# A change to a kernel

A Trainium2 kernel in raw Bass. Each change is traced through the code before it is run; then its result is given, and at the end why.

## The inputs

From the reference program:

~~~python
D_MODEL = 1024
BATCH = 1
SEQ = 256
DEPTH = 2
ATT_HEADS = 8
ATT_HEAD_DIM = 64
ATT_WIDTH = ATT_HEADS * ATT_HEAD_DIM
MOBA_BLOCK = 256
MOBA_TOPK = 3
MOBA_Q_CHUNK = 32
RET_HEADS = 4
RET_HEAD_DIM = 128
RET_WIDTH = RET_HEADS * RET_HEAD_DIM
RET_CHUNK = 128
ROPE_BASE = 10000.0
IN_PROJ_WIDTH = 3 * ATT_WIDTH + 4 * RET_WIDTH
D_FF = 2816
N_EXPERTS = 8
TOP_K = 2
EXPERT_D_FF = 2816
MOE_GROUP = 128
EPS = 1e-6
HEAD_DIM = 64
BLOCK_Q = 128
ROPE_THETA = 10000.0
GRID_W = 64
N_EVEN = (DEPTH + 1) // 2
N_ODD = DEPTH // 2
GMLP_GROUPS = 8
GMLP_GROUP_DIM = 64
GMLP_CHUNK = 128
GMLP_WIDTH = GMLP_GROUPS * GMLP_GROUP_DIM
DIFF_HEADS = 4
DIFF_D = 64
DIFF_V = 2 * DIFF_D
MLA_HEADS = 8
MLA_Q_RANK = 256
MLA_KV_RANK = 128
MLA_NOPE = 64
MLA_ROPE = 32
MLA_V = 64
GQA_Q_HEADS = 8
GQA_KV_HEADS = 2
GQA_GROUP = GQA_Q_HEADS // GQA_KV_HEADS
GQA_DIM = 64
EVEN_IN = 2 * GMLP_WIDTH + 2 * DIFF_HEADS * 2 * DIFF_D + DIFF_HEADS * DIFF_V
EVEN_OUT = GMLP_WIDTH + DIFF_HEADS * DIFF_V
def setup_inputs(seed=0):
    out = dict(first_inputs(seed))
    for name, value in second_inputs(seed + 1).items():
        if name != "x":
            out[name + "_2"] = value
    return out
def setup_inputs(seed=0):
    import zlib
    import numpy as np
    out = dict(_drawn_inputs(seed))
    spreads = {}
    factors = {'ret_out_g': 3.069,
     'ffn1_norm_2': 5.212,
     'ffn2_norm_2': 6.627,
     'ev_norm_2': 3.275,
     'ev_sgu_norm_2': 8.0,
     'ev_b_s_2': 7.55,
     'ev_q_norm_2': 8.0,
     'ev_k_norm_2': 8.0,
     'ev_lam_q1_2': 57.346,
     'ev_lam_k1_2': 56.753,
     'ev_lam_q2_2': 8.0,
     'ev_lam_k2_2': 5.119,
     'ev_sub_norm_2': 23.388,
     'od_norm_2': 8.0,
     'od_cq_norm_2': 8.0,
     'od_ckv_norm_2': 8.0,
     'od_mla_q_norm_2': 8.0,
     'od_mla_k_norm_2': 8.0,
     'od_gqa_q_norm_2': 8.0,
     'od_gqa_k_norm_2': 8.0}
    for name, (base, spread) in spreads.items():
        noise = np.random.default_rng([zlib.crc32(name.encode()), seed]).standard_normal(out[name].shape)
        drawn = base * np.exp(spread * noise) if base else spread * noise
        out[name] = __import__('jax').numpy.asarray(drawn.astype(out[name].dtype))
    for name, factor in factors.items():
        out[name] = (out[name] * factor).astype(out[name].dtype)
    return out
~~~

## The kernel

This version passes the check below. Parts that the changes do not touch are left out, as marked.

~~~python
import numpy as np
import concourse.bass as bass
import concourse.mybir as mybir
from concourse.alu_op_type import AluOpType as ALU
F32 = mybir.dt.float32
F32R = mybir.dt.float32r
BF16 = mybir.dt.bfloat16
U32 = mybir.dt.uint32
ACTF = mybir.ActivationFunctionType
AX = mybir.AxisListType
ds = bass.ds
P = 128
S = 256
NT = S // P
D = 1024
KD = D // P
FF = 2816
STEP_F = 256
STEPS = FF // STEP_F
NE = 8
SLAB = 512
RAW, SPL = 12, 6
UNITS_GU, UNITS_D = 4, 2
# ... lines 24 to 37 stand in the diff
TABLES = {"ident": P, "causal": P, "decay": 4 * S, "ret_cos": NT * 64, "ret_sin": NT * 64,
          "diff_cos": NT * 32, "diff_sin": NT * 32, "mla_cos": NT * 16, "mla_sin": NT * 16,
          "gqa_cos": NT * 32, "gqa_sin": NT * 32, "iota8": NE,
          "iota": P, "before": P}
COLUMNS = [("norm_mix_g", 16), ("norm_ffn_g", 16), ("ffn1_norm_2", 16), ("ffn2_norm_2", 16),
           ("ev_norm_2", 8), ("od_norm_2", 8), ("att_out_g", 8), ("ret_out_g", 8),
           ("ev_b_s_2", 8), ("ev_sub_norm_2", 1), ("od_cq_norm_2", 2), ("od_ckv_norm_2", 1)]
# ... lines 45 to 47 left out
class Engine:
    def __init__(self, nc, queue, name):
        self.q, self.sem, self.count, self.seen = queue, nc.alloc_semaphore(name), 0, {}
    def need(self, *marks):
        for sem, value in marks:
            if self.seen.get(sem.name, 0) < value:
                self.q.wait_ge(sem, value)
                self.seen[sem.name] = value
    def did(self, ins):
        ins.then_inc(self.sem, 1)
        self.count += 1
        return (self.sem, self.count)
    def run(self, marks, op, *args, **kw):
        self.need(*marks)
        return self.did(op(*args, **kw))
def program(nc, io, out):
    sp, act, pe, dve = nc.sync, nc.scalar, nc.tensor, nc.vector
    SP, ACT, PE, DVE = (Engine(nc, q, n) for q, n in
                        ((sp, "sp_count"), (act, "act_count"), (pe, "pe_count"), (dve, "dve_count")))
# ... lines 67 to 69 left out
    def over(name, shape, base, skip=0, dt=F32):
        return nc.alloc_sbuf_tensor_at(name, shape, dt, offset=base + skip)
# ... lines 72 to 79 left out
    xn = sb("xn", [P, NT, D])
    at_xn = nc.sbuf_base - 8192
    aT = [sb("aT_hi", [P, KD, S], F32R), sb("aT_lo", [P, KD, S], F32R)]
    at = nc.sbuf_base
    at_aT = at - 16384
    proj = sb("proj", [P, NT, 3584])
    at_proj = at
    at = nc.sbuf_base
    qkT = sb("qkT", [P, 16, S])
    at_qkT = at
    at = nc.sbuf_base
    probs = sb("probs", [P, 2, NT * S])
    at_probs = at
# ... lines 93 to 97 left out
    acc_sum = [over(f"acc_sum{i}", [P, SLAB], at_rows + 2048 * i) for i in range(2)]
    c_row = over("c_row", [1, D], at_xn)
    small = sb("small", [P, 256])
    c_cols = sb("c_cols", [P, KD])
    gain_cols = sb("gain_cols", [P, 16])
    mod_cols = sb("mod_cols", [P, 32])
    zeros = sb("zeros", [1, SLAB], BF16)
    ones = sb("ones", [1, P])
    bias_cols = sb("bias_cols", [P, 32])
    ada_cols = sb("ada_cols", [P, 32])
# ... lines 108 to 120 stand in the diff
    k_full = over("k_full", [P, NT, 768], at_gates)
    probs_d = over("probs_d", [P, 4, NT * S], at_gates)
    gqa_tmp = over("gqa_tmp", [P, 2048], at_gates)
    mla_tmp = [over(f"mla_tmp{t}", [P, 512], at_proj, 4 * (3584 * t + 2976)) for t in range(NT)]
    mla_qT = [over(f"mla_qT{i}", [P, 4, S], at_aT, 8192 * i) for i in range(2)]
    mla_sq = [over(f"mla_sq{i}", [P, 1024], at_aT, 8192 * i + 4096) for i in range(2)]
    oaT = [over("oaT_hi", [P, 4, S], at_qkT, 0, F32R), over("oaT_lo", [P, 4, S], at_qkT, 4096, F32R)]
    codesT = [over("codesT_hi", [P, 3, S], at_qkT, 0, F32R), over("codesT_lo", [P, 3, S], at_qkT, 3072, F32R)]
    expert_w = sb("expert_w", [P, 2 * NE + 2])
    top_idx = sb("top_idx", [P, NT, 8], U32)
    router = sb("router_sb", [P, KD, NE])
    router_g = sb("router_g", [P, KD, NE])
    router_b = sb("router_b", [P, NE])
    xn_split = [over("xn_hi", [P, NT, D], at_proj, 8192, F32R), over("xn_lo", [P, NT, D], at_proj, 16384, F32R)]
    onehot = over("onehot", [P, NT, 2, P], at_proj, 24576, F32R)
    onehotT = over("onehotT", [P, 2 * NT * P], at_proj, 26624, F32R)
    x_pair = over("x_pair", [P, KD, 2 * P], at_probs)
    ysum = over("ysum", [P, NT, D], at_qkT)
    y_split = [[over(f"y{z}_{part}", [P, D], (at_proj, at_xn)[z], 4096 * i, F32R) for i, part in enumerate(("hi", "lo"))]
# ... lines 140 to 155 left out
    psum = [nc.alloc_psum_tensor(f"bank{i}", [P, 512], F32) for i in range(8)]
# ... lines 157 to 175 left out
    ident = table("ident")
    small_used = [0]
    def tiny(n):
        if small_used[0] + n > 256:
            small_used[0] = 0
        a = small[:, small_used[0]:small_used[0] + n]
        small_used[0] += n
# ... lines 183 to 189 stand in the diff
    def raw_of(u):
        return split_raw[u] if u < len(split_raw) else u + ACC_UNITS
    def accs_before(u):
        return RAW_KINDS[:raw_of(u)].count("a")
    def split_end(u):
        return raw_of(u) + 1
    def load(*parts):
        u, lap = st["load"], st["sp_lap"]
        st["load"] += 1
        slot = u % RAW
        if u >= RAW:
            sp.wait_ge(lo_done, u - RAW + 1 + 12 * lap)
# ... lines 202 to 212 stand in the diff
        n = st["acc"]
        st["acc"] += 1
        r, i, j = acc_raw[n], n // 4, n % 4
        acc = acc_sum[i % 2]
        if j == 0:
            close_accs(i - 1)
        dve.wait_ge(raw_full[r % RAW], 32 * (r // RAW + 1))
        for kk in range(2):
            k = 2 * j + kk
            src, c = raw[r % RAW][:, kk * SLAB:(kk + 1) * SLAB], c_cols[:, k:k + 1]
# ... lines 223 to 225 left out
            else:
                DVE.need(acc_mark[0])
                ins = dve.scalar_tensor_tensor(out=acc[:, :], in0=src, scalar=c, in1=acc[:, :], op0=ALU.mult, op1=ALU.add)
                if kk:
                    ins.then_inc(lo_done, 1)
                    m = (lo_done, r + 1)
# ... lines 232 to 234 left out
        if j == 3:
            acc_waiting.append((i, m))
    acc_mark = [()]
    def split_one():
# ... lines 239 to 243 left out
        if u >= SPL:
            act.wait_ge(unit_free, u - SPL + 1 + 12 * lap)
        act.activation(hi[u % SPL][:, :], raw[r % RAW][:, :], ACTF.Copy).then_inc(hi_done, 1)
        dve.wait_ge(hi_done, u + 1 + 12 * lap)
        dve.tensor_tensor(lo[u % SPL][:, :], raw[r % RAW][:, :], hi[u % SPL][:, :].bitcast(F32),
                          ALU.subtract).then_inc(lo_done, 1)
    def acc_to(n):
        while st["acc"] < n:
            acc_one()
    def split_ahead():
        split_to(st["use"] + SPL - 1)
    def split_to(n):
        while st["split"] < min(n, total):
            split_one()
    def unit(u, k=2, width=512):
        return [s[u % SPL][:, 0:k * width].rearrange("p (k n) -> p k n", k=k) for s in (hi, lo)]
    def passes(bank, left, right, first, last):
        for n, (a, b) in enumerate(((0, 0), (0, 1), (1, 0))):
            ins = pe.matmul(bank, left[a], right[b], start=first and n == 0, stop=last and n == 2)
        return ins
    def proj_load(w, c0, width, kd=KD):
# ... lines 265 to 267 left out
    bank_mark = [()] * 8
    def slab(width, evacuate, turned=None, kd=KD, left=aT):
# ... lines 270 to 272 left out
        for t in range(NT):
            PE.need(*bank_mark[t])
            for j in range(n_units):
                if t == 0:
                    pe.wait_ge(lo_done, split_end(u + j))
# ... lines 278 to 286 left out
                if t == NT - 1:
                    ins.then_inc(unit_free, 1)
# ... lines 289 to 293 left out
        bank_mark[1] = evacuate(1, psum[1][:, 0:width], (unit_free, u + n_units))
    def slab_by_unit(width, evacuate, banks, hook, left=aT, kd=KD, marks=(), ahead=lambda j: None):
# ... lines 296 to 299 left out
        for j in range(n_units):
            pe.wait_ge(lo_done, split_end(u + j))
# ... lines 302 to 311 left out
            ins.then_inc(unit_free, 1)
# ... lines 313 to 326 left out
        half, kp = i // 2, i % 2
        w = unit(u + i)
        for kk in range(2):
# ... lines 330 to 333 left out
    def out_first(left, marks, hook):
# ... lines 335 to 337 left out
        for i in range(4):
            pe.wait_ge(lo_done, split_end(u + i))
            out_unit(u, i, 0, left, True, False)
            out_unit(u, i, 1, left, True, False).then_inc(unit_free, 1)
# ... lines 342 to 345 left out
    def out_second(left, marks, between=lambda: None, gate=None, inside=lambda i: None, ahead=3):
        u = st["use"]
        split_to(u + 4)
        for i in range(4):
            PE.need(*marks[0:2 * (i + 1)])
            pe.wait_ge(lo_done, split_end(u + i))
# ... lines 352 to 356 left out
        for half in range(2):
            bank_mark[4 + half] = gated_add(0, half, psum[4 + half][:, :], (mark00, mark01)[half], gate)
        for i in range(4):
            out_unit(u, i, 1, left, False, True).then_inc(unit_free, 1)
# ... lines 361 to 376 left out
    def pe_gate_up(t, u, g, lap, turned=None):
        if g > 0:
            pe.wait_ge(ffn["ev"].hid, 2 * (g - 1) + t + 1 + 4 * lap)
        for j in range(UNITS_GU):
            if t == 0:
                pe.wait_ge(lo_done, split_end(u + j) + 12 * lap)
# ... lines 383 to 391 left out
            if t == 1:
                ins.then_inc(unit_free, 1)
        if t == 0:
            ins.then_inc(ffn["ev"].gu, 1)
    def silu_mul(t, u_end, g, lap, weight, scale=None):
        if t == 0:
            act.wait_ge(ffn["ev"].gu, g + 1 + 2 * lap)
        else:
            act.wait_ge(unit_free, u_end + 12 * lap)
        if g > 0:
            act.wait_ge(ffn["ev"].hid, 2 * (g - 1) + t + 1 + 4 * lap)
        act.activation(silu_g[:, t, :], psum[t][:, 0:STEP_F], ACTF.Silu,
                       scale=scale(t) if scale else 1.0).then_inc(ffn["ev"].silu, 1)
# ... lines 405 to 424 left out
    def hidT_split(u_before, g, lap):
        act.wait_ge(ffn["ev"].turned, g + 1 + 2 * lap)
        act.wait_ge(unit_free, u_before + 12 * lap)
        act.activation(hidT[0][:, :], psum[2][:, :], ACTF.Copy).then_inc(ffn["ev"].hi, 1)
        dve.wait_ge(ffn["ev"].hi, g + 1 + 2 * lap)
        dve.tensor_tensor(hidT[1][:, :], psum[2][:, :], hidT[0][:, :].bitcast(F32),
                          ALU.subtract).then_inc(ffn["ev"].lo, 1)
    def pe_down(u, g, lap):
        pe.wait_ge(ffn["ev"].lo, g + 1 + 2 * lap)
        for f in range(2):
            pe.wait_ge(lo_done, split_end(u + f) + 12 * lap)
# ... lines 436 to 441 left out
            ins.then_inc(unit_free, 1)
    def pe_down_tile(u, t, last):
        for f in range(2):
            if t == 0:
                pe.wait_ge(lo_done, split_end(u + f))
# ... lines 447 to 451 left out
            if t == 1:
                ins.then_inc(unit_free, 1)
        return ins
    def last_turn(g, t):
        bank = psum[(2, 0)[t]]
# ... lines 457 to 466 left out
        act.activation(dst[0], src, ACTF.Copy).then_inc(ffn["ev"].hi, 1)
        dve.wait_ge(ffn["ev"].hi, g + 1)
        dve.tensor_tensor(dst[1], src, dst[0].bitcast(F32), ALU.subtract).then_inc(ffn["ev"].lo, 1)
        return (ffn["ev"].lo, g + 1)
    def pe_downs_last(u, g, end):
        pe.wait_ge(ffn["ev"].lo, g)
        pe_down_tile(u, 0, False)
        ready = [last_turn(g, 0)]
# ... lines 475 to 511 left out
    def ffn_steps(turned=None, weight=None, scale=None, final=False, aside=None, dense=False):
        begin, end = aside or (lambda *n: None, lambda *n: None)
        g0, u0, lap = ffn["g"], st["use"], st["lap"]
# ... lines 515 to 561 left out
        marks = pe_downs_last(u, g - 1, at_end)
# ... lines 563 to 566 left out
    def set_x(t, mark, halves=(0, 1)):
        x_mark[t] = mark
        for half in halves:
# ... lines 570 to 598 left out
        ins = pe.matmul(psum[3][:, k:k + 1], c_row[:, k * P:(k + 1) * P], ones[:, 0:1], start=True, stop=True)
    m = PE.did(ins)
    m = ACT.run([m], act.activation, c_cols[:, :], psum[3][:, 0:KD], ACTF.Silu)
    bank_mark[3] = (m,)
    c_mark = m
    def vectors_to_columns():
        PE.need(z, start, *bank_mark[3])
        m = PE.did(pe.transpose(psum[3][:, 0:n_cols], vec_rows[0:n_cols, :], ident[0:n_cols, 0:n_cols]))
        m = DVE.run([m], dve.tensor_copy, cols[:, 0:n_cols], psum[3][:, 0:n_cols])
        bank_mark[3] = (m,)
        cols_in[:] = [m]
        set_x(0, start)
        set_x(1, start)
    cols_in = []
    gates_mark = []
    late = []
    def run_late(n=9):
        while late and n:
            late.pop(0)()
            n -= 1
    def rstd_of(ss, n, width, marks):
        v, r = tiny(width), tiny(width)
        a = DVE.run(marks, dve.tensor_scalar, v, ss, 1.0 / n, EPS, ALU.mult, ALU.add)
        b = ACT.run([a], act.activation, v, v, ACTF.Sqrt)
        return r, DVE.run([b], dve.reciprocal, r, v)
    TURN_BANKS = ((2, 3, 4, 5), (6, 7))
    EARLY_BANKS = ((4, 5), (6, 7))
    def turn_tile(src, marks, banks):
        done, n = [], KD // len(banks)
        for i, b in enumerate(banks):
            PE.need(*marks, *bank_mark[b])
            for kk in range(n):
                ins = pe.transpose(psum[b][:, kk * P:(kk + 1) * P], src(n * i + kk), ident)
            done.append((b, range(n * i, n * (i + 1)), PE.did(ins)))
        return done
    def plain_tile(t, turned, gain):
        done = []
        for b, ks, m in turned:
            bank = {k: psum[b][:, (k - ks.start) * P:(k - ks.start + 1) * P] for k in ks}
            for k in ks:
                h = ACT.run([m, *cols_in], act.activation, aT[0][:, k, t * P:(t + 1) * P], bank[k], ACTF.Identity,
                            scale=gain(k))
            for k in ks:
                done.append(DVE.run([h], dve.scalar_tensor_tensor, out=aT[1][:, k, t * P:(t + 1) * P], in0=bank[k],
                                    scalar=gain(k), in1=aT[0][:, k, t * P:(t + 1) * P].bitcast(F32), op0=ALU.mult,
                                    op1=ALU.subtract))
            bank_mark[b] = (done[-1],)
        return done
    def full_pair(V, op, t, group, k, gain, bias, marks):
        b, ks, m = group
        for kk in (k, k + 1):
            a = op([m, *marks], hT_full[:, kk, t * P:(t + 1) * P], psum[b][:, (kk - ks.start) * P:(kk - ks.start + 1) * P],
                   gain(kk), bias(kk))
        bank_mark[b] = (a,)
        return a
    def full_dve(marks, out, bank, gain, bias):
        return DVE.run(marks, dve.tensor_scalar, out, bank, gain, bias, ALU.mult, ALU.add)
    def full_act(marks, out, bank, gain, bias):
        return ACT.run(marks, act.activation, out, bank, ACTF.Identity, scale=gain, bias=bias)
    def pair_of(t, k):
        return [v[:, k:k + 2, t * P:(t + 1) * P] for v in (hT_full, *aT)]
    def hi_pair(t, k, mark):
        part = pair_of(t, k)
        return ACT.run([mark], act.activation, part[1], part[0], ACTF.Copy)
    def lo_pair(t, k, mark):
# ... lines 664 to 674 stand in the diff
        a = full_pair(0, full_act, 0, turned[1], 2, gain, bias, marks)
        done = lo_pair(0, 0, h)
        h = hi_pair(0, 2, a)
        split_to(st["use"] + 3)
        a = full_pair(0, full_act, 0, turned[2], 4, gain, bias, marks)
        done += lo_pair(0, 2, h)
        h = hi_pair(0, 4, a)
        run_late(1)
        split_to(st["use"] + 4)
        run_late()
        a = full_pair(0, full_act, 0, turned[3], 6, gain, bias, marks)
        done += lo_pair(0, 4, h)
        h = hi_pair(0, 6, a)
        return done + lo_pair(0, 6, h)
    def modulated_second(turned, gain, bias, marks):
        fulls = [full_pair(1, full_dve, 1, turned[0], k, gain, bias, marks) for k in (0, 2)]
        fulls += [full_pair(1, full_act, 1, turned[1], k, gain, bias, marks) for k in (4, 6)]
        his = [hi_pair(1, 2 * i, fulls[i]) for i in range(4)]
        return [m for i in range(4) for m in lo_pair(1, 2 * i, his[i])]
    def square_sum(t, ss):
        return ACT.run([x_mark[t]], act.activation, xn[:, t, :], x[:, t, :], ACTF.Square, accum_out=ss[:, t:t + 1])
    def rstd_tile(t):
        ss, v = tiny(2), tiny(2)
        for half in range(2):
            part = slice(half * SLAB, (half + 1) * SLAB)
            a = ACT.run([half_mark[t, half]], act.activation, xn[:, t, part], x[:, t, part], ACTF.Square,
                        accum_out=ss[:, half:half + 1])
            a = ACT.run([a], act.activation, v[:, half:half + 1], ss[:, half:half + 1], (ACTF.Identity, ACTF.Sqrt)[half],
                        bias=v[:, 0:1] if half else eps_col[:, :], scale=1.0 / D)
        r = tiny(1)
        return r, DVE.run([a], dve.reciprocal, r, v[:, 1:2])
    def scaled_turn(t, banks=TURN_BANKS):
        r, m = rstd_tile(t)
        m = DVE.run([m], dve.tensor_scalar, xn[:, t, :], x[:, t, :], r, None, ALU.mult)
        return turn_tile(lambda k: xn[:, t, k * P:(k + 1) * P], [m], banks[t])
    def normed_modulated(gain, bias, marks=()):
# ... lines 711 to 716 left out
        turned = scaled_turn(0)
# ... lines 718 to 723 left out
        marks = [tile(0)[0], None]
# ... lines 725 to 732 left out
        turned = {"marks": marks, "second": second}
        return turned
    def gated_add(t, half, bank, mark, gate=None, factor=1.0, tmp=None):
# ... lines 736 to 746 left out
    def add_ffn(t, half, mark, gate=None, factor=1.0):
        b = 4 + 2 * t + half
        bank_mark[b] = gated_add(t, half, psum[b][:, :], mark, gate, factor)
    def dense_ffn(gate, up, down, turned, g=None, factor=1.0, aside=None):
# ... lines 751 to 754 left out
        scale = (lambda t: r_keep[:, t:t + 1]) if g is None else None
        marks = ffn_steps(turned, scale=scale, final=final, aside=aside, dense=True)
        for half in range(2):
# ... lines 758 to 760 left out
        late.append(lambda: add_ffn(1, 0, marks[1], g, factor))
        late.append(lambda: add_ffn(1, 1, marks[1], g, factor))
    def cols_of(w, c, k, c0=0):
        return w[k * P:(k + 2) * P, ds(c * STEP_F + c0, STEP_F)].rearrange("(k p) n -> p k n", p=P)
    def rows_of(w, c, f):
        return w[ds(c * STEP_F + f * P, P), :]
    mod_done = sem("mod_done")
    ada_full = [sem("ada_full0"), sem("ada_full1")]
    ada_steps, ada_added, ada_rows = sem("ada_steps"), sem("ada_added"), sem("ada_rows")
    ADA_SLABS = 6 * D // SLAB
    def load_ada(marks):
        pool = nc.gpsimd
# ... lines 773 to 783 stand in the diff
        for dst, src in row_smalls:
            nc.gpsimd.dma_start(dst, src).then_inc(rows_in[0], 16)
    def ada_sums(n, i, half):
        acc = ada_sum[n % 2]
        if n and half == 0:
            dve.wait_ge(ada_rows, n + i)
        for k in range(half * KD // 2, (half + 1) * KD // 2):
            j, kk = k // 2, k % 2
            src, c = ada_slot[j % 2][:, kk, :], c_cols[:, k:k + 1]
            if kk == 0:
                dve.wait_ge(ada_full[j % 2], 16 * (2 * n + j // 2 + 1) + 32 * i)
            if k == 0:
                ins = dve.tensor_scalar(acc[:, :], src, c, None, ALU.mult)
            else:
                dve.wait_ge(ada_steps, 8 * n + k + 8 * i)
                ins = dve.scalar_tensor_tensor(out=acc[:, :], in0=src, scalar=c, in1=acc[:, :],
                                               op0=ALU.mult, op1=ALU.add)
            ins.then_inc(ada_steps, 1)
    def ada_out(n, i=0):
# ... lines 803 to 810 left out
        if n < STEPS - 2:
            act.wait_ge(ada_added, n + 1 + i)
            dst, src = (mod_rows[:, 0:SLAB], psum[3][:, :]) if n == 0 else (ada_cols[:, ds((n - 1 + i) * 4, 4)], psum[3][:, 0:4])
            act.activation(dst, src, ACTF.Copy).then_inc(ada_rows, 1)
    bias_in, gates_in, bias_mark = [], [], []
    def fetch_bias(layer, marks):
        b = io["ada_b"][layer:layer + 1, :]
        bias_in[:] = [fetch(f"bias_in{layer}", marks, *((bias_pieces[16 * i:16 * i + 16, :], b[:, c * D:(c + 2) * D]
                                                        .rearrange("a (k p) -> (a k) p", p=P)) for i, c in enumerate((0, 3))))]
    def fetch_gates(layer, marks):
# ... lines 821 to 843 stand in the diff
        return DVE.run([mark, *cols_in], dve.scalar_tensor_tensor, out=gain_cols[:, 8 * half + ks.start:8 * half + ks.stop],
# ... lines 845 to 904 stand in the diff
        while acc_waiting and acc_waiting[0][0] < upto:
            i, m = acc_waiting.pop(0)
            layer, n = ACC_SLABS[i]
            acc, ps = acc_sum[i % 2], psum[bank]
            PE.need(m, *bank_mark[bank])
            if n // 2 in (2, 5):
                m = PE.did(pe.matmul(ps[:, :], ones_sq[:, :], acc[:, :], start=True, stop=True))
                part = gates[:, n // 6, (n % 2) * SLAB:(n % 2 + 1) * SLAB]
                a = DVE.run([m, gates_in[0]], dve.tensor_tensor, part, part, ps[:, :], ALU.add)
                gates_mark[:] = [a]
            else:
# ... lines 916 to 923 stand in the diff
            acc_closed[i] = (m,)
    def accs_ripe():
        return max(0, (st["acc"] - 2) // 4)
    def second_conditioning(n):
        if n == STEPS - 1:
            PE.need(bias_in[0])
            m = PE.did(pe.transpose(psum[1][:, 0:32], bias_pieces[:, :], ident[0:32, 0:32]))
            ada_out(n - 1)
            bias_mark[:] = [DVE.run([m], dve.tensor_copy, bias_cols[:, :], psum[1][:, 0:32])]
            dve.wait_ge(ada_rows, STEPS - 2)
            m = DVE.run(bias_mark, dve.tensor_tensor, mod_cols[:, :], ada_cols[:, :], bias_cols[:, :], ALU.add)
            part = gates[:, 1, 0:SLAB]
            DVE.run([gates_in[0]], dve.tensor_tensor, part, part, mod_rows[:, 0:SLAB], ALU.add)
            part = gates[:, 1, SLAB:]
            gates_mark[:] = [DVE.run([(ada_added, STEPS - 1)], dve.tensor_tensor, part, part, psum[3][:, :], ALU.add)]
            bank_mark[3] = (gates_mark[0],)
            mod_marks[:] = [modulated_gain(1, half, range(8), m) for half in range(2)]
# ... lines 941 to 950 left out
    def rope(x1, x2, cos, sin, shape, marks, at=0):
# ... lines 952 to 959 left out
    def causal_heads(n, width, q, k, v, marks):
        bank, turn_bank = psum[4], psum[5]
        rs, rr, nmax = tiny(NT * n), tiny(NT * n), tiny(2 * NT)
        turned_of, pv_of, ready, kept = {}, {}, {}, {}
# ... lines 964 to 987 left out
        def values(h):
            PE.need(*kept[h], *(() if h else (*bank_mark[6], *bank_mark[7])))
            pT, at = probsT[:, h % 2, :], slice(h * width, (h + 1) * width)
# ... lines 991 to 1011 left out
    def turn_pairs(src, banks, marks, at, scale=None):
# ... lines 1013 to 1029 left out
    def turn_half(src, banks, marks, gain, dst, d0=0):
# ... lines 1031 to 1051 left out
    def fold_final():
        PE.need(final_in[0], *bank_mark[5])
        m = PE.did(pe.transpose(psum[5][:, 0:KD], final_rows[:, :], ident[0:KD, 0:KD]))
        at = col_at["ffn1_norm_2"]
        m = DVE.run([m], dve.tensor_tensor, final_cols[:, :], psum[5][:, 0:KD], cols[:, at:at + KD], ALU.mult)
        bank_mark[5] = (m,)
# ... lines 1058 to 1065 left out
        route.update(folded=[a], rows_of_b=(rows_of_b, b))
# ... lines 1067 to 1071 left out
        bank_mark[7] = (m,)
        route["folded"].append(m)
    def hybrid_mixer(layer):
        turned = first_turned if layer == 0 else normed_modulated(lambda k: gain_cols[:, k:k + 1],
                                                                  lambda k: mod_cols[:, k:k + 1], mod_marks)
# ... lines 1077 to 1138 left out
        def slot(n):
# ... lines 1140 to 1182 left out
            if n == 30:
                chain["T"] = turn_half(lambda t, k: xn[:, t, SLAB + k * P:SLAB + (k + 1) * P], (0, 2), o_r,
                                       lambda k: col("ret_out_g", 4 * layer + k), aT, 4)
            if n % 4 == 1:
                close_accs(accs_ripe(), 1 if n >= 28 else 7 if n == 25 else 0 if (n // 4) % 2 else 2)
        slab(SLAB, out_of_bank(0), turned)
        split_ahead()
        slot(2)
        for s in range(1, 7):
# ... lines 1192 to 1198 stand in the diff
                route["rstd"](0)
                route["turn"](0, 0)
                route["turn"](0, 1)
        out_second([a[:, 4:8, :] for a in aT], chain["T"], between, 0, inside, 0 if layer else 2)
        if layer:
            load_rows([*acc_closed[len(ACC_SLABS) - 1], x_mark[0]])
        else:
            load_ada([first_done])
    def diff_heads(v, r_q, neg_lam, marks):
# ... lines 1208 to 1238 left out
        def subtract(h):
# ... lines 1240 to 1252 left out
        def turn(h):
# ... lines 1254 to 1262 left out
            act.activation(weights_T[:, h, :], psum[3][:, :], ACTF.Copy).then_inc(kept, 1)
# ... lines 1264 to 1280 left out
    def even_mixer():
        DVE.need(rows_in)
        turned = normed_plain(lambda k: col("ev_norm_2", k))
        w = io["ev_w_in_2"][0]
        U, V, Q, K, VB = range(5)
# ... lines 1286 to 1292 left out
        def columns(c):
            return proj[:, :, c * SLAB:(c + 1) * SLAB].rearrange("p t (n d) -> p t n d", n=8)
# ... lines 1295 to 1454 left out
    def free_heads(q, k, v, r, banks, pv_of_head, marks):
# ... lines 1456 to 1481 left out
        def turn(i, b=7):
# ... lines 1483 to 1493 left out
            act.activation(probsT[:, i % 2, :], psum[b][:, :], ACTF.Copy).then_inc(kept, 1)
# ... lines 1495 to 1518 left out
    def odd_mixer():
        turned = normed_plain(lambda k: col("od_norm_2", k))
        w = io["od_w_in_2"][0]
        CQ, CKV, KPE, GQ, GK, GV, UQ, UKV = 0, 256, 384, 416, 928, 1056, 1184, 1952
# ... lines 1523 to 1614 left out
        def one_unit():
            u = st["use"]
            split_to(u + 1)
            pe.wait_ge(lo_done, split_end(u))
            return u
        def used(ins, u):
            ins.then_inc(unit_free, 1)
# ... lines 1622 to 1624 left out
        def project_ukv():
# ... lines 1626 to 1629 left out
            for i, b in enumerate(banks):
# ... lines 1631 to 1635 left out
                dst, scale = proj[:, t, UKV + half * SLAB:UKV + (half + 1) * SLAB], r[:, NT + t:NT + t + 1]
# ... lines 1637 to 1641 left out
        def project_uq(i):
# ... lines 1643 to 1646 left out
            for t in range(NT):
                b, at = ((1, 0)[t], 0) if i == 0 else (5, 256 * t)
# ... lines 1649 to 1655 left out
            for t in range(NT):
                b, at = ((1, 0)[t], 0) if i == 0 else (5, 256 * t)
# ... lines 1658 to 1688 left out
        def turn_mla(src, js, dst, banks, marks, scale=None):
# ... lines 1690 to 1708 left out
            c["gain"] = [v, DVE.run([], dve.tensor_tensor, v[:, 0:64], row("od_mla_q_norm_2")[:, 0:64], row("od_mla_k_norm_2")[:, 0:64],
                                    ALU.mult), DVE.run([], dve.memset, v[:, 64:96], 1.0)]
# ... lines 1711 to 1843 left out
    def route_tokens():
# ... lines 1845 to 1887 left out
            pe.matmul(psum[3][:, 16:32], table("before"), by_tile[0], start=True, stop=False)
# ... lines 1889 to 1918 left out
        def first_pair():
            hot = route["hot"]
            split_to(st["use"] + 4)
            mark = {}
# ... lines 1923 to 1957 left out
        def rest(most):
# ... lines 1959 to 1974 left out
            e, ready = ratio()
# ... lines 1976 to 1985 left out
        route.update(turn=turn, rstd=rstd, rest=rest)
# ... lines 1987 to 2016 left out
        before = dict(st)
        with nc.If_cmp(most, SLOTS, "IS_GT"):
            experts_on_all_tokens()
        after = dict(st)
# ... lines 2021 to 2053 left out
        gain = lambda k: final_cols[:, k:k + 1]
# ... lines 2055 to 2057 left out
        marks = [plain_tile(0, groups[0:2], gain), None]
# ... lines 2059 to 2080 left out
        turned = {"marks": marks, "second": second}
# ... lines 2082 to 2084 left out
    def experts_on_all_tokens():
        g0, ffn["ev"] = ffn["g"], ev_all
        u0, split = st["use"], st["split"]
# ... lines 2088 to 2144 left out
    def experts_on_slots():
        ev = ev_slots
        A, B, V = (Engine(nc, q, "slots_" + n) for q, n in ((act, "act"), (pe, "pe"), (dve, "dve")))
        u0, split = st["use"], st["split"]
# ... lines 2149 to 2151 left out
        def gate_up(j0, z, g, lap, marks=None):
# ... lines 2153 to 2155 left out
            for j in (j0, j0 + 1):
                if marks:
                    B.need(marks[j])
                pe.wait_ge(lo_done, split_end(u + j) + 12 * lap)
# ... lines 2160 to 2164 left out
                ins.then_inc(unit_free, 1)
        def hidden(g, lap):
            act.wait_ge(unit_free, unit_of(u0, g + 1) + 12 * lap)
# ... lines 2168 to 2182 left out
        def turned_split(g, lap):
            act.wait_ge(ev.turned, g + 1 + 2 * lap)
            act.wait_ge(unit_free, unit_of(u0, g + 1) + 12 * lap)
            act.activation(hidT[0][:, 0:S], psum[2][:, 0:S], ACTF.Copy).then_inc(ev.hi, 1)
            dve.wait_ge(ev.hi, g + 1 + 2 * lap)
            dve.tensor_tensor(hidT[1][:, 0:S], psum[2][:, 0:S], hidT[0][:, 0:S].bitcast(F32),
                              ALU.subtract).then_inc(ev.lo, 1)
        def down_by_half(g):
# ... lines 2191 to 2193 left out
            for half in range(2):
                for f in range(2):
                    if half == 0:
                        pe.wait_ge(lo_done, split_end(u + f))
                    ins = passes(psum[4 + half][:, :], [a[:, f * P:(f + 1) * P] for a in hidT],
                                 [s[(u + f) % SPL][:, half * SLAB:(half + 1) * SLAB] for s in (hi, lo)], False, f == 1)
                    if half:
                        ins.then_inc(unit_free, 1)
# ... lines 2202 to 2204 left out
        def down(g, lap, first=False, last=False):
# ... lines 2206 to 2209 left out
            for f in range(2):
                pe.wait_ge(lo_done, split_end(u + f) + 12 * lap)
# ... lines 2212 to 2215 left out
                ins.then_inc(unit_free, 1)
# ... lines 2217 to 2234 left out
        def gather(p, half):
# ... lines 2236 to 2242 left out
            for k in range(4 * half, 4 * half + 4):
                a = A.run([m, *aT_ready.get(2 * p - 1, ())], act.activation, x_pair[:, k, :],
                          psum[6 + (k // 2) % 2][:, (k % 2) * S:(k % 2 + 1) * S], ACTF.Identity,
                          scale=gain_cols[:, 8 + k:9 + k], bias=mod_cols[:, 16 + k:17 + k])
            bank_67[0] = (a,)
            gathered[p] = (a,)
        def split_expert(e):
            z = e % 2
            if e > 1:
                act.wait_ge(unit_free, unit_of(u0, STEPS * (e - 1)))
# ... lines 2253 to 2300 left out
        def give_last(t, half):
            bank, at = psum[4 + 2 * t + half], slice(S + t * P, S + (t + 1) * P)
# ... lines 2303 to 2305 left out
            pe.matmul(bank[:, :], onehotT[:, at], y_split[1][1][:, part], start=False, stop=True).then_inc(moe_y, 1)
# ... lines 2307 to 2369 left out
    def ffn_2(name, layer, turned=None):
        turned = turned or normed_plain(lambda k: col(f"{name}_norm_2", 8 * layer + k))
# ... lines 2372 to 2375 left out
        turned = normed_modulated(lambda k: gain_cols[:, 8 + k:9 + k], lambda k: mod_cols[:, 16 + k:17 + k], mod_marks)
# ... lines 2377 to 2385 left out
        bank_mark[3] = ((ada_rows, STEPS - 2),)
# ... lines 2387 to 2402 left out
def tables_of_shapes():
    f = np.float32
    pos = np.arange(S)
    out = {"ident": np.eye(P, dtype=f)}
    causal = np.where(pos[None, :] <= pos[:, None], 0.0, -1e30).astype(f)
    out["causal"] = causal[0:P, 0:P]
    gamma = np.log(1.0 - 2.0 ** (-5.0 - np.arange(4, dtype=np.float64)))
    diff = pos[None, :] - np.arange(P)[:, None]
    out["decay"] = (np.where(diff >= 0, np.exp(np.maximum(diff, 0)[None] * gamma[:, None, None]), 0.0)
                    * P ** -0.5).astype(f).transpose(1, 0, 2)
    def angles(p, dim):
        inv = f(10000.0) ** (-np.arange(dim // 2, dtype=f) / f(dim // 2))
        ang = p.astype(f)[:, None] * inv.astype(f)[None, :]
        return [g(ang).astype(f).reshape(NT, P, dim // 2).transpose(1, 0, 2) for g in (np.cos, np.sin)]
    for name, dim in (("ret", 128), ("diff", 64), ("mla", 32)):
        out[name + "_cos"], out[name + "_sin"] = angles(pos, dim)
    row_angle, col_angle = angles(pos // 64, 32), angles(pos % 64, 32)
    for i, n in enumerate(("gqa_cos", "gqa_sin")):
        out[n] = np.concatenate([row_angle[i], col_angle[i]], axis=2)
    out["iota8"] = np.tile(np.arange(NE, dtype=f), (P, 1))
# ... lines 2423 to 2434 stand in the diff
    program(nc, io, out)
    result = run_bass_kernel_spmd(nc, [arrays], core_ids=[0])
    return result.results[0]["out"]
~~~

## The check

Each version is built for the chip and then run in the instruction-level simulator with its race detector on. The run must end, and the outputs must be finite and agree with the reference within bounds. A version can fail by a data race, a semaphore race, a deadlock, NaN or inf, wrong values, a read of memory that it has not written, or a refusal by the build. The simulator fills memory that was never written with NaN and refuses most reads of bytes that still belong to an earlier tile.

## Change 1, to the kernel above

~~~diff
--- before.py
+++ after.py
@@ -24,14 +24,14 @@
 FFN_UNITS = STEPS * (UNITS_GU + UNITS_D)
 EPS = 1e-6
 SLOTS = P
-COND_UNITS = 16
+COND_ACCS = 16
 MIX_UNITS = 36
 COND_ORDER = (0, 2, 1, 3)
-ACC_SLABS = [(0, n) for n in (4, 5, 6, 7, 8, 9)] + [(1, n) for n in (4, 5, 10, 11)]
+ACC_SLABS = [(0, n) for n in COND_ORDER] + [(0, n) for n in (4, 5, 6, 7, 8, 9)] + [(1, n) for n in (4, 5, 10, 11)]
 FFN_SLABS = [(0, 10)] + [(1, n) for n in (0, 1, 2, 3, 6, 7, 8, 9)] + [(0, 11)]
 def mix_kinds(sums):
     return "".join("s" + "a" * sums(i) for i in range(MIX_UNITS))
-RAW_KINDS = ("s" * COND_UNITS + mix_kinds(lambda i: 1 if 8 <= i < 22 or 24 <= i < 34 else 0)
+RAW_KINDS = ("a" * COND_ACCS + mix_kinds(lambda i: 1 if 8 <= i < 22 or 24 <= i < 34 else 0)
              + "s" * FFN_UNITS + mix_kinds(lambda i: 1 if 8 <= i < 22 or 27 <= i < 29 else 0))
 ACC_UNITS = 4 * len(ACC_SLABS)
 assert RAW_KINDS.count("a") == ACC_UNITS
@@ -108,13 +108,11 @@
     r_keep = sb("r_keep", [P, NT])
     eps_col = sb("eps_col", [P, 1])
     mod_rows = over("mod_rows", [P, 6 * D], at_proj)
-    cs_wide = over("cs_wide", [P, KD, P], at_proj, 24 * 1024)
     silu_g = over("silu_g", [P, NT, STEP_F], at_qkT, 8192)
     hid = over("hid", [P, NT, STEP_F], at_qkT, 10240)
     hidT = [over("hidT_hi", [P, 2 * S], at_qkT, 12288, F32R), over("hidT_lo", [P, 2 * S], at_qkT, 14336, F32R)]
     ada_slot = [over(f"ada_slot{i}", [P, 2, SLAB], at_qkT, 4096 * i) for i in range(2)]
     ada_sum = acc_sum
-    cT = [over("cT_hi", [P, KD, P], at_qkT, 0, F32R), over("cT_lo", [P, KD, P], at_qkT, 4096, F32R)]
     vec_rows = over("vec_rows", [P, P], at_xn, 4096)
     bias_pieces = sb("bias_pieces", [32, P])
     rope_tmp = over("rope_tmp", [P, 2048], at_qkT, 8192)
@@ -183,7 +181,7 @@
         return a
     raw_full = [sem(f"raw_full{i}") for i in range(RAW)]
     hi_done, lo_done, unit_free = sem("hi_done"), sem("lo_done"), sem("unit_free")
-    stage_units = [COND_UNITS, 36, FFN_UNITS, 36, NE * FFN_UNITS, 0, FFN_UNITS, 28, FFN_UNITS, FFN_UNITS, 23, FFN_UNITS]
+    stage_units = [36, FFN_UNITS, 36, NE * FFN_UNITS, 0, FFN_UNITS, 28, FFN_UNITS, FFN_UNITS, 23, FFN_UNITS]
     total = sum(stage_units)
     st = {"load": 0, "split": 0, "use": 0, "lap": 0, "sp_lap": 0, "acc": 0, "acc_load": 0}
     split_raw = [r for r, kind in enumerate(RAW_KINDS) if kind == "s"]
@@ -202,11 +200,12 @@
         for dst, src in parts:
             sp.dma_start(dst(raw[slot]), src).then_inc(raw_full[slot], 32 // len(parts))
         if RAW_KINDS[u + 1:u + 2] == "a":
-            n = st["acc_load"]
-            st["acc_load"] += 1
-            layer, c = ACC_SLABS[n // 4][0], ACC_SLABS[n // 4][1] * SLAB
-            v = io["ada_w"][layer][:, c:c + SLAB].rearrange("(k p) n -> p k n", p=P)
-            load((lambda r: r[:, :].rearrange("p (k n) -> p k n", k=2), v[:, 2 * (n % 4):2 * (n % 4) + 2, :]))
+            load_acc()
+    def load_acc():
+        n = st["acc_load"]
+        st["acc_load"] += 1
+        layer, c = ACC_SLABS[n // 4]
+        load((lambda r: r[:, :], io["ada_units"][layer][c, n % 4]))
     acc_closed, acc_waiting = {}, []
     acc_raw = [r for r, kind in enumerate(RAW_KINDS) if kind == "a"]
     def acc_one():
@@ -664,11 +663,6 @@
         part = pair_of(t, k)
         m = DVE.run([mark], dve.tensor_tensor, part[2], part[0], part[1].bitcast(F32), ALU.subtract)
         return [m, m]
-    def modulated_half(t, turned, gain, bias, marks, half):
-        op = (full_dve, full_act)[half]
-        fulls = [full_pair(t, op, t, turned[half], k, gain, bias, marks) for k in (4 * half, 4 * half + 2)]
-        his = [hi_pair(t, 4 * half + 2 * i, fulls[i]) for i in range(2)]
-        return [m for i in range(2) for m in lo_pair(t, 4 * half + 2 * i, his[i])]
     def modulated_first(turned, gain, bias, marks):
         a = full_pair(0, full_dve, 0, turned[0], 0, gain, bias, marks)
         h = hi_pair(0, 0, a)
@@ -773,11 +767,11 @@
         for m in marks:
             pool.wait_ge(*m)
         for n, (layer, c) in enumerate(FFN_SLABS):
-            v = io["ada_w"][layer][:, c * SLAB:(c + 1) * SLAB].rearrange("(k p) n -> p k n", p=P)
             for j in range(4):
                 if n or j > 1:
                     pool.wait_ge(ada_steps, 8 * n + 2 * j - 2)
-                pool.dma_start(ada_slot[j % 2][:, :, :], v[:, 2 * j:2 * j + 2, :]).then_inc(ada_full[j % 2], 16)
+                pool.dma_start(ada_slot[j % 2][:, :, :], io["ada_units"][layer][c, j].rearrange("p (k n) -> p k n", k=2))\
+                    .then_inc(ada_full[j % 2], 16)
     def load_rows(marks):
         for m in marks:
             nc.gpsimd.wait_ge(*m)
@@ -821,23 +815,11 @@
         b = io["ada_b"][layer:layer + 1, :]
         gates_in[:] = [fetch(f"gates_in{layer}", marks, *((gates[:, g, :], b[:, c * D:(c + 1) * D].to_broadcast([P, D]))
                                                           for g, c in enumerate((2, 5))))]
-    def row_columns(c0, slabs, mark, bias=False):
-        PE.need(mark, *bank_mark[3])
-        if bias:
-            PE.need(bias_in[0])
-            pe.transpose(psum[3][:, 32:64], bias_pieces[:, :], ident[0:32, 0:32])
-        for i, n in enumerate(slabs):
-            for j in range(4):
-                at = n * SLAB + j * P
-                ins = pe.matmul(psum[3][:, 4 * i + j:4 * i + j + 1], mod_rows[0:1, at:at + P], ones[:, 0:1],
-                                start=True, stop=True)
-        m = PE.did(ins)
-        if bias:
-            bias_mark[:] = [DVE.run([m], dve.tensor_copy, bias_cols[:, :], psum[3][:, 32:64])]
-        m = DVE.run([m, *bias_mark], dve.tensor_tensor, mod_cols[:, c0:c0 + 4 * len(slabs)], psum[3][:, 0:4 * len(slabs)],
-                    bias_cols[:, c0:c0 + 4 * len(slabs)], ALU.add)
-        bank_mark[3] = (m,)
-        return m
+    def bias_columns():
+        PE.need(bias_in[0], *bank_mark[3])
+        m = PE.did(pe.transpose(psum[3][:, 32:64], bias_pieces[:, :], ident[0:32, 0:32]))
+        bias_mark[:] = [DVE.run([m], dve.tensor_copy, bias_cols[:, :], psum[3][:, 32:64])]
+        bank_mark[3] = tuple(bias_mark)
     def modulated_gain(layer, half, ks, mark):
         name = ("norm_mix_g", "norm_ffn_g")[half]
         at = col_at[name] + 8 * layer
@@ -845,60 +827,41 @@
                        in0=mod_cols[:, 16 * half + 8 + ks.start:16 * half + 8 + ks.stop], scalar=1.0,
                        in1=cols[:, at + ks.start:at + ks.stop], op0=ALU.add, op1=ALU.mult)
     def first_conditioning():
-        w = io["ada_w"][0]
-        for n in COND_ORDER:
-            v = w[:, n * SLAB:(n + 1) * SLAB].rearrange("(k p) n -> p k n", p=P)
-            for k in range(0, KD, 2):
-                load((lambda r: r[:, :].rearrange("p (k n) -> p k n", k=2), v[:, k:k + 2, :]))
-        a = DVE.run([c_mark], dve.tensor_copy, cs_wide[:, :, :], c_cols[:, :].unsqueeze(2).to_broadcast([P, KD, P]))
-        h = ACT.run([a], act.activation, cT[0][:, :, :], cs_wide[:, :, :], ACTF.Copy)
-        left_mark = DVE.run([h], dve.tensor_tensor, cT[1][:, :, :], cs_wide[:, :, :],
-                            cT[0][:, :, :].bitcast(F32), ALU.subtract)
+        load_acc()
         fetch_bias(0, ())
         fetch_gates(0, ())
-        PE.need(left_mark)
-        u0 = st["use"]
-        split_to(u0 + 4)
-        turned, gain, rows_done, aT_marks = [], [], [], [[], []]
-        def modulated(t, half):
-            aT_marks[t] += modulated_half(t, turned[t], lambda k: gain_cols[:, k:k + 1], lambda k: mod_cols[:, k:k + 1], gain, half)
-        def columns(i, mark):
-            n = COND_ORDER[i]
-            rows_done.append(row_columns(8 * (n // 2) + 4 * (n % 2), [n], mark, i == 0))
-        evicted = []
-        for i, n in enumerate(COND_ORDER):
-            bank, u = psum[i % 3], u0 + 4 * i
-            PE.need(*bank_mark[i % 3])
-            for j in range(4):
-                pe.wait_ge(lo_done, split_end(u + j))
-                wv = unit(u + j)
-                for kk in range(2):
-                    k = 2 * j + kk
-                    ins = passes(bank[:, :], [a[:, k, :] for a in cT], [r[:, kk, :] for r in wv], k == 0, k == KD - 1)
-                ins.then_inc(unit_free, 1)
-            st["use"] = u + 4
-            split_to(u0 + (8, 12, 16, 16)[i])
-            m = ACT.run([(unit_free, u + 4)], act.activation, mod_rows[0:1, n * SLAB:(n + 1) * SLAB], bank[0:1, :], ACTF.Copy)
-            bank_mark[i % 3] = (m,)
-            evicted.append(m)
-            if i == 1:
-                vectors_to_columns()
-                columns(0, evicted[0])
-            if i == 2:
-                columns(1, evicted[1])
-                gain.append(modulated_gain(0, 0, range(0, 4), rows_done[-1]))
-                ACT.need(*cols_in)
-                turned.extend(scaled_turn(t, EARLY_BANKS) for t in range(NT))
-        columns(2, evicted[2])
-        columns(3, evicted[3])
-        gain.append(modulated_gain(0, 0, range(4, 8), rows_done[-1]))
-        split_to(u0 + 17)
-        modulated(0, 0)
-        split_to(u0 + 18)
-        modulated(0, 1)
-        split_to(u0 + 20)
-        modulated(1, 0)
-        modulated(1, 1)
+        gain, bias = (lambda k: gain_cols[:, k:k + 1]), (lambda k: mod_cols[:, k:k + 1])
+        DVE.need(c_mark)
+        acc_to(4)
+        vectors_to_columns()
+        bias_columns()
+        ACT.need(*cols_in)
+        acc_to(6)
+        close_accs(1, 2)
+        acc_to(8)
+        roots = [rstd_tile(t) for t in range(NT)]
+        scaled = [ACT.run([m], act.activation, xn[:, t, :], x[:, t, :], ACTF.Identity, scale=r) for t, (r, m) in enumerate(roots)]
+        turned = [turn_tile(lambda k, t=t: xn[:, t, k * P:(k + 1) * P], [scaled[t]], EARLY_BANKS[t]) for t in range(NT)]
+        acc_to(9)
+        close_accs(2, 2)
+        ready = modulated_gain(0, 0, range(0, 4), bank_mark[2][0])
+        fulls = [[full_pair(t, full_act, t, turned[t][0], k, gain, bias, [ready]) for k in (0, 2)] for t in range(NT)]
+        his = [[hi_pair(t, 2 * i, fulls[t][i]) for i in range(2)] for t in range(NT)]
+        acc_to(12)
+        aT_marks = [[m for i in range(2) for m in lo_pair(t, 2 * i, his[t][i])] for t in range(NT)]
+        acc_to(13)
+        close_accs(3, 2)
+        acc_to(16)
+        split_to(1)
+        close_accs(4, 2)
+        ready = modulated_gain(0, 0, range(4, 8), bank_mark[2][0])
+        for t in range(NT):
+            a = full_pair(t, full_dve, t, turned[t][1], 4, gain, bias, [ready])
+            split_to(2 + 2 * t)
+            b = full_pair(t, full_act, t, turned[t][1], 6, gain, bias, [ready])
+            h = [hi_pair(t, 4, a), hi_pair(t, 6, b)]
+            aT_marks[t] += lo_pair(t, 4, h[0]) + lo_pair(t, 6, h[1])
+            split_to(3 + t)
         first_turned["marks"] = aT_marks
     first_turned = {}
     def close_accs(upto=len(ACC_SLABS), bank=5):
@@ -916,8 +879,8 @@
                 for j in range(4):
                     ins = pe.matmul(ps[:, j:j + 1], acc[:, j * P:(j + 1) * P], ones_sq[:, 0:1], start=True, stop=True)
                 m = PE.did(ins)
-                c0 = 16 + 4 * (n - 6)
-                a = DVE.run([m], dve.tensor_tensor, mod_cols[:, c0:c0 + 4], ps[:, 0:4], bias_cols[:, c0:c0 + 4], ALU.add)
+                c0 = 4 * n if n < 4 else 16 + 4 * (n - 6)
+                a = DVE.run([m, *bias_mark], dve.tensor_tensor, mod_cols[:, c0:c0 + 4], ps[:, 0:4], bias_cols[:, c0:c0 + 4], ALU.add)
                 if n == 9:
                     mod_marks[:] = [modulated_gain(0, 1, range(8), a)]
             bank_mark[bank] = (a,)
@@ -1192,7 +1155,7 @@
             slab_by_unit(SLAB, out_of_bank(s), (2, 3) if s % 2 else (0, 1), lambda j: slot(4 * s + j))
         first_done = out_first(oaT, oaT_marks, lambda i: slot(28 + i))
         def between():
-            acc_to(ACC_UNITS if layer else 24)
+            acc_to(ACC_UNITS if layer else COND_ACCS + 24)
             close_accs(bank=1)
         def inside(i):
             if layer and i == 2:
@@ -2423,12 +2386,15 @@
     out["iota"] = np.tile(np.arange(P, dtype=f), (P, 1))
     out["before"] = np.triu(np.ones((P, P), f), 1)
     return np.concatenate([np.ascontiguousarray(out[n]).reshape(P, -1) for n in TABLES], axis=1).astype(f)
+def units_of_slabs(w):
+    return np.ascontiguousarray(w.reshape(2, 4, 2, P, 12, SLAB).transpose(0, 4, 1, 3, 2, 5)).reshape(2, 12, 4, P, 2 * SLAB)
 def kernel(**inputs):
     import concourse.bacc as bacc
     from concourse.bass_utils import run_bass_kernel_spmd
     nc = bacc.Bacc("TRN2", target_bir_lowering=False, num_devices=1)
     arrays = {name: np.ascontiguousarray(a) for name, a in inputs.items()}
     arrays["tables"] = tables_of_shapes()
+    arrays["ada_units"] = units_of_slabs(arrays.pop("ada_w"))
     io = {name: nc.dram_tensor(name, a.shape, mybir.dt.from_np(a.dtype), kind="ExternalInput").ap()
           for name, a in arrays.items()}
     out = nc.dram_tensor("out", (1, S, D), F32, kind="ExternalOutput").ap()
~~~

### Trace

1. The diff, hunk by hunk.
 - Constants: `COND_ACCS = 16`; `ACC_SLABS` gains four leading slabs; `RAW_KINDS` opens with 16 "a".
 - Buffers: `cs_wide` (proj) and `cT` (qkT) go.
 - `stage_units` loses its first 16.
 - `load`/`load_acc`: the source becomes `ada_units`; `raw`, `raw_full`, `lo_done`.
 - `modulated_half` is removed.
 - `load_ada`: new DRAM source, same `ada_slot`, `ada_full`.
 - `row_columns` gives way to `bias_columns` (bank 3).
 - `first_conditioning` is rewritten: `acc_sum`, banks 2 and 4 to 7, `xn`, `hT_full`, `aT`.
 - `close_accs`: new `c0`, and `bias_mark` joins the marks.
 - `between`: 24 becomes `COND_ACCS + 24`.
 - Host: `units_of_slabs`; `ada_w` is popped.

2. Counts. The first mixer contributes 14 + 10 = 24 "a", the second 14 + 2 = 16, and the head 16: 56 in all. `ACC_SLABS` has 4 + 6 + 4 = 14 entries, and 4 * 14 = 56, so the assert holds. `split_raw[0]` is 16, hence `split_end(0)` = 17. Four added slabs keep the parity of `i % 2` for the later ones. In `between`, 16 + 24 = 40 accumulations close slabs 0 to 9, ending with `(0, 9)`, which sets `mod_marks`. The counts agree.

3. Does one `load_acc()` load sixteen units? `load` at u=0 sees `RAW_KINDS[1] == "a"` and calls `load_acc` again; the chain runs to u=15, where `RAW_KINDS[16]` is "s". Each load has one part, so `raw_full` rises by 32. Unit 0 uses slot 0 and value 32, unit 7 slot 7 and value 32, unit 15 slot 3 and value 64; `32 * (r // RAW + 1)` gives the same values. Loads 12 to 15 wait for `lo_done` of 1 to 4.

4. Can the bias fetch deadlock behind those loads? The fetches are traced after load 15, which needs `lo_done` 4. `acc_to(4)` supplies it before DVE meets any copy that depends on `bias_in`; it needs only `c_mark` and `raw_full` 0 to 3. Mixer raw 16 takes slot 4 and needs `lo_done` 5, which comes from acc 4. No cycle here.

5. Host layout. Rows split as (4, 2, 128) = (j, kk, p) and columns as (12, 512); `transpose(0, 4, 1, 3, 2, 5)` yields layer, c, j, p, kk, n. One unit `[c, j]` is [128, 1024], with kk outside n. `acc_one` reads `kk * SLAB` and weights it by `c_cols[:, 2j+kk]`, which is row block 2j+kk. The `load_ada` rearrangement to "p k n" matches. Other uses of `ada_w` in left-out lines cannot be judged.

6. `acc_sum` reuse. `acc_to(9)` starts i=2 on `acc_sum[0]`; `close_accs(1, 2)` has read it already for i=0. `acc_to(13)` starts i=3 on `acc_sum[1]`, after i=1 was closed. The exact wait at k=0 stands in lines 223 to 225, left out; `acc_closed[i] = (m,)` is the mark kept for it. The automatic `close_accs(i - 1)` finds nothing left to close at i=2 or i=3.

7. Columns. `COND_ORDER` 0, 2, 1, 3 gives `c0` 0, 8, 4, 12, equal to the removed `8 * (n // 2) + 4 * (n % 2)`. `bias_columns` transposes [32, 128] into bank 3 columns 32 to 63 after `bank_mark[3]`, copies them, and leaves the copy as the bank's mark. The adds wait on `bias_mark`. The first gain reads columns 8 to 11 behind the mark of slab 2; the bias columns 0 to 3 were written by an earlier counted DVE instruction. The second gain sits behind slab 3, with slab 1 earlier. All are written before they are read.

8. `xn` overlays. `vec_rows` lies at `at_xn + 4096`, the start of tile 1, and `rstd_tile(1)` squares into it. `ACT.need(*cols_in)` remains before `rstd_tile`, and `cols_in` follows the transpose that read `vec_rows`. `c_row` was read before the Silu on ACT. The new ACT scale of `x` by `r` waits for the reciprocal, which follows the squares. This closes on those marks.

9. Splits. `split_to(1)` comes after `acc_to(16)`, so `lo_done` is 16 and the split raises it to 17. Splits 0 to 3 use fewer than `SPL` slots, so no `unit_free` wait arises, and `hi_done` counts 1 to 4. ACT's hi copy of split 0 follows `fulls` and `his` in ACT's queue, and the DVE mark `ready` that `fulls` wait on precedes it.

10. PSUM banks of the turns. `EARLY_BANKS` gives two banks per tile, hence n = 4 transposes per bank: `turned[0][1]` is bank 5 with k 4 to 7, `turned[1][1]` bank 7 with k 4 to 7. In the first half, `full_act` reads banks 4 and 6 for both pairs: one engine per bank. The second half has `a = full_pair(t, full_dve, t, turned[t][1], 4, ...)` and `b = full_pair(t, full_act, t, turned[t][1], 6, ...)`. For t=0, DVE therefore reads bank 5 columns 0 to 255 and ACT reads bank 5 columns 256 to 511.

11. Is b ordered after a? `full_pair` calls `op([m, *marks], ...)`, with m the PE transpose mark and marks `[ready]`. `ready` is the gain, counted on DVE before a. Neither names a, nor does `full_pair` consult `bank_mark[b]`; it only overwrites it. Between them stands `split_to(2)`: its ACT part waits on raw data and writes hi slot 1, and its DVE part waits on `hi_done`. That makes DVE wait for ACT, not ACT for a, and it comes after a in DVE's queue. The first ACT wait on a is `hi_pair(t, 4, a)`, issued after b. So a and b both become ready at `ready`.

12. Could time separate them? ACT's hi copy of split 1 does not depend on `ready` and may finish earlier; then both engines start on bank 5 from the same mark. For t=1, `split_to(4)` stands between, and ACT has waited for tile 0's a only, so bank 7 has the same open pair. The Trainium skill's PSUM page states that ScalarE and VectorE reading one bank and quadrant at once collide, reads against reads and disjoint columns included. The removed `modulated_half` took one engine per bank through `(full_dve, full_act)[half]`, so this pairing is new.

13. Does the dropped mark of a matter to the next PE user of bank 5? `bank_mark[5]` holds only b, but the later `lo_pair` marks in `aT_marks` follow a on DVE, so mixer matmuls come after it. No second fault there.

14. Weighing. Counts, semaphores, layout and overlays close. What remains open is DVE and ACT reading bank 5, then bank 7, with no wait between; it arises early and is likely in time on most schedules. The doubt is whether the detector counts two reads of one bank as a conflict. The forecast is a PSUM bank conflict in `first_conditioning`.

Verdict before the run: it fails with a data race (chance of passing: 35 in 100).

### Result

The version failed with a data race.

~~~text
PsumBankConflict: PSUM bank conflict (core 0): Activation READ(bank5) and the earlier DVE READ(bank5) both use PSUM bank 5, partitions 0-31, and nothing orders them: the earlier instruction is DVE instruction #54 and engine Activation is only synchronized with DVE instructions through #52.
Prior Instruction I-341 : DVE TensorScalarPtr out=[dt.float32@hT_full_84_set+1280:[[2048, 128], [1, 128]]] in=[dt.float32@bank5_set+128:[[512, 128], [1, 128]], dt.float32@gain_cols_set+5:[[16, 128], [1, 1]], dt.float32@mod_cols_set+5:[[32, 128], [1, 1]]] op0=AluOpType.mult reverse0=False op1=AluOpType.add reverse1=False apply_transpose=False is_tensor_scalar_addr=False is_scalar_tensor_tensor=False is_tensor_tensor_scan=False negate_second_output=False  update:S[dve_count]++1
Current Instruction I-347 : ACT Activation wait:S[dve_count]>=35 out=[dt.float32@hT_full_84_set+1536:[[2048, 128], [1, 128]]] in=[dt.float32@bank5_set+256:[[512, 128], [1, 128]], dt.float32@mod_cols_set+6:[[32, 128], [1, 1]], dt.float32@gain_cols_set+6:[[16, 128], [1, 1]], 0] func=ActivationFunctionType.Identity  update:S[act_count]++1
~~~

## Trying a fix

Steps 10 to 12 found this: DVE #54 is the second read of `a` in bank 5 (`gain_cols` +5), I-347 the first of `b` (+6), whose wait at 35 reaches only #52. The call of `b` must also wait for `a`, in both tiles.

~~~diff
--- before.py
+++ after.py
@@ -859,5 +859,5 @@
             a = full_pair(t, full_dve, t, turned[t][1], 4, gain, bias, [ready])
             split_to(2 + 2 * t)
-            b = full_pair(t, full_act, t, turned[t][1], 6, gain, bias, [ready])
+            b = full_pair(t, full_act, t, turned[t][1], 6, gain, bias, [ready, a])
             h = [hi_pair(t, 4, a), hi_pair(t, 6, b)]
             aT_marks[t] += lo_pair(t, 4, h[0]) + lo_pair(t, 6, h[1])
~~~

`a` is the count of DVE's second read, so ACT enters bank 5, and for tile 1 bank 7, only after DVE has left it, and `bank_mark` then covers both engines. No cycle arises: `a` stands in DVE's queue before the split that waits on ACT, and ACT's part of that split stands before `b`. No count or space changes. A second fault in the later mixer or in left-out lines remains the risk, a modest one. Chance of passing: 83 in 100.

The patched version passed the check.

The pass confirms that ordering `b` after `a` is enough for the checker in both tiles; the patched version was not run on a chip. The patch cures the fault and adds no more order than two engines sharing a bank need. It gives up the overlap of DVE's and ACT's reads in each tile's second half. `modulated_first` and `modulated_second` give each turned bank to one engine, so they need no such mend.

## Why change 1 failed

The rule, from the message and from the Trainium skill's PSUM page, is that two engines on one bank and quadrant must be ordered, reads included. Before the change, `modulated_half` took one `op` and one `turned[half]` per call, so no bank of the turns was read by both engines.

On a chip the skill page reports `PSUM_COLLISION` and wrong data for overlapping ScalarE and VectorE reads, disjoint columns included, so an overlap would do harm.

The trace in hindsight. The forecast was right. Step 11 decided it, and the run settles the doubt in step 14: the checker does count two reads of one bank.

Step 12 also holds for bank 7. By the time ACT reaches tile 1's b it has waited only for tile 0's a, through `hi_pair(0, 4, a)`. None of its other waits in this part, among them those on `ready` and on marks of ACT itself, covers tile 1's a. The failing run stopped at bank 5 and did not reach that pair; the patched version orders it too, since the patched line stands in the loop over both tiles.

Step 6 rested on left-out lines.

To carry over. When a change lets two engines use the same bank and quadrant of PSUM, check that a wait orders their accesses, two reads included; a shared producer mark does not, and disjoint columns do not help.
